# A change to a kernel

A Trainium2 kernel in raw Bass. Each change is traced through the code before it is run; then its result is given, and at the end why.

## The inputs

From the reference program:

~~~python
D_MODEL = 1024
BATCH = 1
SEQ = 256
DEPTH = 2
GRID_W = 64
CTX_LEN = 256
N_MIXERS = 2
N_ATT_LAYERS = (DEPTH + 1) // 2
N_MLSTM_LAYERS = DEPTH // 2
ATT_HEADS = 8
ATT_KV_HEADS = 2
ATT_GROUP = ATT_HEADS // ATT_KV_HEADS
ATT_HEAD_DIM = D_MODEL // ATT_HEADS
ROPE_PAIRS_PER_AXIS = ATT_HEAD_DIM // 4
ROPE_THETA = 10000.0
Q_BLOCK = 128
MLSTM_HEADS = 4
MLSTM_V_DIM = D_MODEL // MLSTM_HEADS
MLSTM_QK_DIM = MLSTM_V_DIM // 2
MLSTM_CONV_W = 3
MLSTM_CHUNK = 64
D_FF = 2816
N_MOD = 9
DEEPNORM_ALPHA = (2.0 * DEPTH) ** 0.25
DEEPNORM_BETA = (8.0 * DEPTH) ** -0.25
LN_EPS = 1e-5
RMS_EPS = 1e-6
DEPTH_2 = 1
N_HEADS = 8
HEAD_DIM = 64
V_DIM = 2 * HEAD_DIM
QK_WIDTH = N_HEADS * 2 * HEAD_DIM
ATTN_WIDTH = N_HEADS * V_DIM
SUBLN_EPS = 1e-5
LRU_WIDTH = D_MODEL
LRU_BLOCKS = 16
LRU_BLOCK_W = LRU_WIDTH // LRU_BLOCKS
CONV_WIDTH = 4
LRU_C = 8.0
N_GROUPS = 4
EXPERTS_PER_GROUP = 8
N_EXPERTS = N_GROUPS * EXPERTS_PER_GROUP
TOP_K_INNER = 2
EXPERT_FF = 512
ROUTER_BIAS_SCALE = 0.01
def setup_inputs(seed=0):
    out = dict(first_inputs(seed))
    for name, value in second_inputs(seed + 1).items():
        if name != "x":
            out[name + "_2"] = value
    return out
def setup_inputs(seed=0):
    import zlib
    import numpy as np
    out = dict(_drawn_inputs(seed))
    spreads = {}
    factors = {'att_q_gain': 8.0,
     'att_k_gain': 8.0,
     'ml_conv_b': 8.0,
     'ml_norm_g': 8.0,
     'lam_q1_2': 8.0,
     'b_rg_2': 26.897,
     'b_ig_2': 5.445,
     'b_rt_group_2': 15.097,
     'b_rt_expert_2': 9.683,
     'g_ple_2': 6.895}
    for name, (base, spread) in spreads.items():
        noise = np.random.default_rng([zlib.crc32(name.encode()), seed]).standard_normal(out[name].shape)
        drawn = base * np.exp(spread * noise) if base else spread * noise
        out[name] = __import__('jax').numpy.asarray(drawn.astype(out[name].dtype))
    for name, factor in factors.items():
        out[name] = (out[name] * factor).astype(out[name].dtype)
    return out
~~~

## The kernel

This version passes the check below. Parts that the changes do not touch are left out, as marked.

~~~python
from contextlib import ExitStack
import numpy as np
import concourse.bass as bass
from concourse import mybir
P = 128
D = 1024
KD = D // P
SEQ = 256
CTX = 256
TOK = SEQ + CTX
FF = 2816
FFB = FF // P
HALF_A, HALF_B = 12, 10
TILE = 2048
RING = 3
N_MOD = 9
# ... lines 17 to 22 stand in the diff
ATT_SCALE = 128 ** -0.5
ML_SCALE = 128 ** -0.5
DIFF_SCALE = 64 ** -0.5
LAM_INIT = 0.8 - 0.6
# ... lines 27 to 35 left out
FIRST = {}
_n = 0
for _name, _count in PLAN:
    FIRST[_name] = (_n, _n + _count)
# ... lines 40 to 47 left out
VEC_AT = {}
_n = 0
for _name, _count in VECTORS:
    VEC_AT[_name] = _n
# ... lines 52 to 58 stand in the diff
    CONST_AT[_name] = _n
    _n += _count
N_CONST = _n
KEPT_CONST = CONST_AT["cos"]
START_VEC = VEC_AT["ln_g"]
GATE_ROWS = 64
# ... lines 65 to 69 left out
AX_X = mybir.AxisListType.X
class Signal:
    def __init__(self, sem):
        self.sem, self.n = sem, 0
# ... lines 74 to 76 left out
def program(nc, stream, vec_d, const_d, x_d, p_d, ada_d, out_d):
    ctx = ExitStack()
    with ctx:
        def sb(name, shape, dt=F32):
            return ctx.enter_context(nc.sbuf_tensor(name, shape, dt))
        def sig(name):
            return Signal(ctx.enter_context(nc.semaphore(name)))
        raw = sb("raw", [P, RING, TILE])
        whi = sb("whi", [P, RING, TILE], F32R)
        wlo = sb("wlo", [P, RING, TILE], F32R)
        h = sb("h", [P, KD, TOK])
        xm = sb("xm", [P, 2, KD, TOK], F32R)
        hid = sb("hid", [P, 2, HALF_A, TOK], F32R)
        work = sb("work", [P, 12, TOK])
        tmp = sb("tmp", [P, 4, TOK])
# ... lines 92 to 94 left out
        ones_one = sb("ones_one", [P, SEQ])
# ... lines 96 to 99 left out
        small = sb("small", [P, 64])
        idx8 = sb("idx8", [P, 2, 2, 8], U32)
        bank = [ctx.enter_context(nc.psum_tensor(f"bank{i}", [P, 2, 512], F32)) for i in range(4)]
        def ps(i):
            return bank[i // 2][:, i % 2, :]
        def pair(i):
            return bank[i]
# ... lines 107 to 109 left out
        def cst(name, w, i=0):
            a = CONST_AT[name] + i * w
            return const[:, a:a + w]
        ident = cst("ident", 128)
        def mod(layer, part, s, k):
            return mods[:, s, layer, part, k:k + 1]
        landed = [ctx.enter_context(nc.semaphore(f"landed{i}")) for i in range(RING)]
        hi_done = ctx.enter_context(nc.semaphore("hi_done"))
        lo_done = ctx.enter_context(nc.semaphore("lo_done"))
        tile_used = ctx.enter_context(nc.semaphore("tile_used"))
        def each_tile(eng, t0, t1, body):
            turns = (t1 - t0) // RING
            done = 0
            if turns >= 2:
                with eng.Fori(0, turns) as i:
                    for j in range(RING):
                        body(i * RING + (t0 + j), (t0 + j) % RING, i + (t0 + j + ADA_TILES) // RING, i * RING + j)
# ... lines 127 to 143 stand in the diff
            nc.scalar.copy(whi[:, slot, :], raw[:, slot, :]).then_inc(hi_done, 1)
        def split_next(act, n, slot, turn):
            if isinstance(n, int) and n + RING >= TILES:
                act.wait_ge(tile_used, n + 1)
                return
            split_hi(act, n + RING, slot, turn + 1)
        def plain_splits(act, t0, t1):
            each_tile(act, t0, t1, lambda n, slot, turn, _: split_next(act, n, slot, turn))
        def mm3(pe, out, w_hi, w_lo, x_hi, x_lo, start):
# ... lines 153 to 160 stand in the diff
                        ready(k)
                    at = slice(k * 256 + b * P, k * 256 + b * P + P)
                    last = mm3(pe, outs[b], whi[:, slot, at], wlo[:, slot, at],
                               xm[:, 0, k, cols], xm[:, 1, k, cols], start and k == 0)
            last.then_inc(tile_used, 1)
        def t_unit(pe, n, slot, outs, blocks, fresh):
            pe.wait_ge(lo_done, n + 1)
            for t in range(blocks):
                at = slice(t * P, t * P + P)
                for k in range(KD):
                    w = slice(k * 256, k * 256 + 256)
                    start = k == 0 and t % 2 == 0 if fresh else k == 0
# ... lines 173 to 180 stand in the diff
                width = x_hi.shape[-1]
                start = first and kk == 0 and (width == TOK or ko % 2 == 0)
                return mm3(pe, outs[ko], whi[:, slot, at], wlo[:, slot, at], x_hi, x_lo, start)
            if signal is None:
# ... lines 185 to 187 left out
            else:
                for ko in range(KD):
                    for kk in range(2):
                        last = one(kk, ko)
                    if ko < KD - 1:
                        last.then_inc(signal.sem, 1)
            last.then_inc(tile_used, 1)
# ... lines 195 to 200 left out
        d_block, res = sig("d_block"), sig("res")
# ... lines 202 to 204 left out
        vlink, slink, tlink = sig("vlink"), sig("slink"), sig("tlink")
        def linked(eng, link):
            def run(ins):
                ins.then_inc(link.sem, 1)
                link.n += 1
                eng.wait_ge(link.sem, link.n)
            return run
        class Modulated:
# ... lines 213 to 216 left out
            def act(self, act):
                for k in range(KD):
                    if k >= 2:
                        act.wait_ge(xm_r.sem, self.r + k - 1)
                    for s in range(self.s):
                        at = slice(s * SEQ, s * SEQ + SEQ)
                        nc.scalar.activation(tmp[:, k % 2, at], h[:, k, at], ACT.Identity,
                                             bias=mod(self.layer, self.part, s, k),
                                             scale=mod(self.layer, self.part + 1, s, k)).then_inc(xm_f.sem, 1)
            def dve(self, dve):
                w = slice(0, self.width)
                for k in range(KD):
                    dve.wait_ge(xm_f.sem, self.f + self.s * (k + 1))
                    nc.vector.tensor_copy(xm[:, 0, k, w], tmp[:, k % 2, w]).then_inc(xm_h.sem, 1)
                    dve.wait_ge(xm_h.sem, self.h + k + 1)
                    nc.vector.tensor_tensor(xm[:, 1, k, w], tmp[:, k % 2, w], xm[:, 0, k, w].bitcast(F32),
                                            ALU.subtract).then_inc(xm_r.sem, 1)
                    nc.vector.tensor_scalar(h[:, k, w], h[:, k, w], ALPHA, None, ALU.mult).then_inc(xm_a.sem, 1)
            def ready(self, pe):
                return lambda k: pe.wait_ge(xm_r.sem, self.r + k + 1)
        class Residual:
# ... lines 238 to 240 left out
            def dve(self, dve):
                outs = d_outs(self.width)
                for ko in range(KD):
# ... lines 244 to 248 left out
                    for s in range(self.s):
                        at = slice(s * SEQ, s * SEQ + SEQ)
# ... lines 251 to 254 left out
        class LayerNorm:
# ... lines 256 to 269 left out
            def dve(self, dve):
                w = slice(0, self.width)
                dve.wait_ge(mean_done.sem, self.m + 1)
                for k in range(KD):
                    nc.vector.scalar_tensor_tensor(out=h[:, k, w], in0=ps(0)[:, w], scalar=-1.0 / D, in1=h[:, k, w],
                                                   op0=ALU.mult, op1=ALU.add).then_inc(cent.sem, 1)
                dve.wait_ge(std_done.sem, self.s + 1)
                nc.vector.reciprocal(tmp[:, 3, w], tmp[:, 2, w]).then_inc(rstd_done.sem, 1)
                dve.wait_ge(rstd_done.sem, self.r + 1)
                for k in range(KD):
                    nc.vector.tensor_tensor(h[:, k, w], h[:, k, w], tmp[:, 3, w], ALU.mult).then_inc(normed.sem, 1)
            def act(self, act):
                w = slice(0, self.width)
                for k in range(KD):
# ... lines 284 to 286 left out
                    nc.scalar.activation(tmp[:, k % 2, w], h[:, k, w], ACT.Square).then_inc(squared.sem, 1)
# ... lines 288 to 294 left out
        class RmsNorm:
# ... lines 296 to 300 left out
            def act(self, act):
                w = slice(0, SEQ)
                for k in range(KD):
                    if self.after is not None:
                        act.wait_ge(res.sem, self.after.r + k + 1)
                    if k >= 2:
                        act.wait_ge(var_step.sem, self.v + k - 1)
                    nc.scalar.activation(tmp[:, k % 2, w], h[:, k, w], ACT.Square).then_inc(squared.sem, 1)
# ... lines 309 to 311 left out
            def pe(self, pe):
                w = slice(0, SEQ)
                for k in range(KD):
# ... lines 315 to 328 stand in the diff
                        run(nc.vector.tensor_copy(xm[:, 0, k, w], out))
                        nc.vector.tensor_tensor(xm[:, 1, k, w], out, xm[:, 0, k, w].bitcast(F32),
                                                ALU.subtract).then_inc(xm_r.sem, 1)
            def ready(self, pe):
                return lambda k: pe.wait_ge(xm_r.sem, self.x + k + 1)
        def stage(t0, t1, tensor, vector, scalar):
            with nc.Block(no_gpsimd_drain=True) as block:
                @block.sync
                def _(sp):
                    load_tiles(sp, min(t0 + 2 * RING, TILES), min(t1 + 2 * RING, TILES))
                @block.gpsimd
                def _(pool):
                    split_lo(pool, min(t0 + RING, TILES), min(t1 + RING, TILES))
                @block.scalar
                def _(act):
                    scalar(act)
                @block.vector
                def _(dve):
                    vector(dve)
                @block.tensor
                def _(pe):
# ... lines 350 to 354 left out
        with nc.Block(no_gpsimd_drain=True) as block:
            @block.sync
            def _(sp):
                for slot in range(RING):
                    sp.dma_start(raw[:, slot, :], stream[slot]).then_inc(landed[slot], 16)
                with sp.Fori(1, ADA_TILES // RING) as i:
                    for slot in range(RING):
                        sp.wait_ge(ada_used.sem, (i - 1) * RING + slot + 1)
                        sp.dma_start(raw[:, slot, :], stream[i * RING + slot]).then_inc(landed[slot], 16)
                for slot in range(RING):
                    sp.wait_ge(ada_used.sem, ADA_TILES - RING + slot + 1)
                    sp.dma_start(raw[:, slot, :], stream[ADA_TILES + slot]).then_inc(landed[slot], 16)
                for slot in range(RING):
                    sp.wait_ge(lo_done, slot + 1)
                    sp.dma_start(raw[:, slot, :], stream[ADA_TILES + RING + slot]).then_inc(landed[slot], 16)
            @block.gpsimd
            def _(pool):
# ... lines 372 to 374 left out
            def _(act):
# ... lines 376 to 711 left out
            def tensor(pe):
                for d in range(t0, t1):
                    pe.wait_ge(xm_r.sem, b_r + 2 * (d - t0) + 2)
                    d_unit(pe, d, d % RING, outs, lambda kk, j=d - t0: (xm[:, 0, 2 * j + kk, w], xm[:, 1, 2 * j + kk, w]),
                           d == t0, d_block if d == t1 - 1 else None)
                ln.pe(pe)
            def scalar(act):
                plain_splits(act, t0, t1)
                ln.act(act)
            def vector(dve):
                run = linked(dve, vlink)
                for k in range(KD):
                    run(nc.vector.tensor_copy(xm[:, 0, k, w], source(k)))
                    nc.vector.tensor_tensor(xm[:, 1, k, w], source(k), xm[:, 0, k, w].bitcast(F32), ALU.subtract)\
                        .then_inc(xm_r.sem, 1)
                rs.dve(dve)
                ln.dve(dve)
            stage(t0, t1, tensor, vector, scalar)
        flat_hid = [hid[:, a, :, :].rearrange("p a b -> p (a b)") for a in range(2)]
# ... lines 731 to 849 left out
        cols_ready, select_in = sig("cols_ready"), sig("select_in")
        def mlstm_core():
# ... lines 852 to 857 left out
            select = tmp[0:GATE_ROWS, 1:3, :].rearrange("p a b -> p (a b)").rearrange("p (r c) -> p r c", r=8)
# ... lines 859 to 861 left out
            def tensor(pe):
# ... lines 863 to 865 left out
                pe.wait_ge(select_in.sem, 16)
                pe.wait_ge(cols_ready.sem, 1)
                def front(i):
# ... lines 869 to 878 left out
                    at = slice(t * P, t * P + P)
# ... lines 880 to 909 left out
                    middle(i)
                    if i >= 1:
                        back_end(i - 1)
# ... lines 913 to 919 stand in the diff
                        hd, t = items[i]
                        act.wait_ge(ml_args.sem, i + 1)
                        for back in range(2):
# ... lines 923 to 929 left out
            def vector(dve):
# ... lines 931 to 943 left out
                    run(nc.vector.tensor_tensor(work[:, 6, own], work[:, 6, own], cst("tri_f", 128), ALU.add))
# ... lines 945 to 947 left out
                def probs(i):
# ... lines 949 to 963 left out
                    nc.vector.scalar_tensor_tensor(out=work[:, 8, :], in0=work[:, 8, :], scalar=small[:, 4:5],
                                                   in1=work[:, 9, :], op0=ALU.mult, op1=ALU.add).then_inc(ml_prob.sem, 1)
                def split(i):
# ... lines 967 to 1004 left out
        lat = slice(0, SEQ)
        spare = slice(SEQ, TOK)
        g8 = work[:, 0:4, :].rearrange("p a b -> p (a b)").rearrange("p (k t) -> p k t", k=KD)
# ... lines 1008 to 1108 left out
            def tensor(pe):
                for u in range(12):
                    n = t0 + u
                    if u >= 8:
                        pe.wait_ge(qkv_evac.sem, u - 7)
                    outs = [ps(u % 8)[:, b * 256:b * 256 + 256] for b in range(2)]
                    if u < 8:
                        c_unit(pe, n, n % RING, outs, lat)
                    else:
                        t_unit(pe, n, n % RING, outs, 2, False)
# ... lines 1119 to 1135 left out
                def evacuate(u):
                    dve.wait_ge(tile_used, t0 + u + 1)
                    if u < 8:
                        dst = [(dq if u < 4 else dk)[a][:, 2 * (u % 4):2 * (u % 4) + 2, :] for a in range(2)]
                    else:
                        dst = [dv[a][:, :, (u - 8) * 256:(u - 8) * 256 + 256] for a in range(2)]
                    src = ps(u % 8).rearrange("p (a b) -> p a b", a=2)
                    run(nc.vector.tensor_copy(dst[0], src))
                    nc.vector.tensor_tensor(dst[1], src, dst[0].bitcast(F32), ALU.subtract).then_inc(qkv_evac.sem, 1)
# ... lines 1145 to 1163 left out
        def diff_attention():
# ... lines 1165 to 1237 left out
            def vector(dve):
# ... lines 1239 to 1246 left out
                            run(nc.vector.tensor_tensor(own, own, cst("tri_f", 128), ALU.add))
# ... lines 1248 to 1257 left out
                for i in range(8):
# ... lines 1259 to 1275 left out
                    src = ps(4).rearrange("p (a b) -> p a b", a=2)
                    run(nc.vector.tensor_copy(pt[0], src))
                    nc.vector.tensor_tensor(pt[1], src, pt[0].bitcast(F32), ALU.subtract).then_inc(s["df_split"], 1)
# ... lines 1279 to 1281 left out
        def mix():
# ... lines 1283 to 1302 left out
            def scalar(act):
                plain_splits(act, t0, t1)
            def vector(dve):
# ... lines 1306 to 1311 left out
                dve.wait_ge(tile_used, t0 + 4)
                for k in range(KD):
                    run(nc.vector.tensor_tensor(i8[:, k, :], i8[:, k, :], high[k], ALU.mult))
                dve.wait_ge(tile_used, t0 + 8)
# ... lines 1316 to 1321 left out
                rs.dve(dve)
            stage(t0, t1, tensor, vector, scalar)
        route = work[:, 8, 0:128].rearrange("p (t c) -> p t c", t=2)
# ... lines 1325 to 1342 stand in the diff
                    a = small[:, 20 * t:20 * t + 20]
                    act.wait_ge(rt_max.sem, 2 * t + 1)
                    nc.scalar.activation(a[:, 12:16], route[:, t, 0:4], ACT.Exp, bias=a[:, 8:9], accum_out=a[:, 9:10])\
                        .then_inc(rt_exp.sem, 1)
                    act.wait_ge(rt_max.sem, 2 * t + 2)
# ... lines 1348 to 1354 stand in the diff
                    idx_f = a[:, 16:18]
                    idx = r[:, 56:64].bitcast(U32)
                    run(nc.vector.tensor_tensor(r[:, 0:36], ps(2)[:, t * 256:t * 256 + 36], v("b_rt", 0, 36), ALU.add))
# ... lines 1358 to 1382 left out
                    for g in range(GROUPS):
                        last = nc.vector.tensor_scalar(comb[:, t, 8 * g:8 * g + 8], r[:, 40:48], r[:, 48 + g:49 + g], None,
                                                       ALU.mult)
                        if not (t == 1 and g == GROUPS - 1):
                            run(last)
# ... lines 1388 to 1397 stand in the diff
            outs = d_outs(SEQ)
            eh = [flat_hid[a][:, 0:8 * SEQ].rearrange("p (b k t) -> p b k t", b=2, k=4) for a in range(2)]
            def up_tile(e, j):
                return t0 + j if isinstance(e, int) and e == 0 else e * 6 + (t0 - 2 + j)
            def down_tile(e, j):
                return e * 6 + (t0 + 8 + j) if not (isinstance(e, int) and e == EXPERTS - 1) else t1 - 2 + j
            def up_slot(first, j):
                return (t0 + j) % RING if first else (t0 - 2 + j) % RING
            def down_slot(last, j):
                return (t1 - 2 + j) % RING if last else (t0 + 8 + j) % RING
            def turn(n_expr_base, e):
                return e * 2 + (n_expr_base + ADA_TILES) // RING
            def over_experts(eng, up, down):
                up(0, 0)
                with eng.Fori(0, (EXPERTS - 2) // 2) as i:
                    for b in (1, 0):
                        e = i * 2 + (1 if b else 2)
                        up(e, b)
                        down(i * 2 + (0 if b else 1), 1 - b)
# ... lines 1417 to 1423 stand in the diff
                    if not first:
                        pe.wait_ge(ex_r.sem, e * 4)
                    pe.matmul(ps(3)[:, lat], ones_one[0:EXPERTS, 0:P], comb_e, start=True, stop=True)\
                        .then_inc(ex_spread.sem, 1)
                    for j in range(4):
# ... lines 1429 to 1447 stand in the diff
                        n = up_tile(e, j)
                        base = t0 + j if first else t0 - 2 + j
                        split_next(act, n, base % RING, turn(base, e))
                        act.wait_ge(tile_used, n + 1)
# ... lines 1452 to 1455 left out
                def down(e, b):
                    last = isinstance(e, int) and e == EXPERTS - 1
                    for j in range(2):
                        n = down_tile(e, j)
                        if last:
                            split_next(act, n, n % RING, (n + ADA_TILES) // RING)
                        else:
# ... lines 1463 to 1469 stand in the diff
                def weigh(e):
                    nc.vector.tensor_scalar(comb_e, comb_t, ident[0:EXPERTS, e:e + 1] if isinstance(e, int)
                                            else const[0:EXPERTS, bass.ds(e, 1)], None, ALU.mult).then_inc(ex_weight.sem, 1)
                def up(e, b):
                    for j in range(4):
# ... lines 1475 to 1484 left out
                        nc.vector.tensor_copy(eh[0][:, b, j, :], work[:, 4 + j % 2, lat]).then_inc(ex_h.sem, 1)
                        dve.wait_ge(ex_h.sem, e * 4 + (j + 1))
                        nc.vector.tensor_tensor(eh[1][:, b, j, :], work[:, 4 + j % 2, lat], eh[0][:, b, j, :].bitcast(F32),
# ... lines 1488 to 1501 stand in the diff
        def ple():
            t0, t1 = FIRST["ple"]
            rms = RmsNorm("g_ple")
            b_res = res.take(KD)
            outs = d_outs(SEQ)
            p_raw = work[:, 10, :].rearrange("p (k t) -> p k t", k=2)
            def tensor(pe):
                pe.wait_ge(p_split.sem, 1)
                d_unit(pe, t0, t0 % RING, outs, lambda kk: (xm[:, 0, kk, spare], xm[:, 1, kk, spare]), True)
                rms.pe(pe)
                for u in range(4):
                    n = t0 + 1 + u
                    c_unit(pe, n, n % RING, [ps(u)[:, b * 256:b * 256 + 256] for b in range(2)], lat,
                           rms.ready(pe) if u == 0 else None)
            def scalar(act):
# ... lines 1517 to 1519 left out
                for u in range(4):
                    n = t0 + 1 + u
                    split_next(act, n, n % RING, (n + ADA_TILES) // RING)
                    act.wait_ge(tile_used, n + 1)
                    nc.scalar.activation(g8[:, 2 * u:2 * u + 2, :],
                                         ps(u).rearrange("p (a b) -> p a b", a=2), ACT.Sigmoid).then_inc(ple_gate.sem, 1)
            def vector(dve):
# ... lines 1527 to 1532 left out
                for k in range(KD):
# ... lines 1534 to 1536 left out
                    nc.vector.tensor_tensor(h[:, k, lat], h[:, k, lat], g8[:, k, :], ALU.add).then_inc(res.sem, 1)
            stage(t0, t1, tensor, vector, scalar)
        def last_norm():
            rms = RmsNorm("g_final")
            def scalar(act):
                rms.act(act)
                act.wait_ge(out_ready.sem, 1)
                act.dma_start(out_d, work[:, 0:KD, lat]).then_inc(out_sent.sem, 16)
                act.wait_ge(out_sent.sem, 16)
            def vector(dve):
                rms.dve(dve, split=False)
                nc.vector.tensor_copy(small[:, 0:1], small[:, 1:2]).then_inc(out_ready.sem, 1)
# ... lines 1549 to 1571 left out
def pack_stream(a):
# ... lines 1573 to 1578 left out
    def columns(w, first=0, count=None):
# ... lines 1580 to 1585 left out
        at = slice(j * P, j * P + P)
        add(column_tile(np.concatenate([w_gate[:, at], w_up[:, at]], axis=1), slice(0, 256)))
    def ffn(w_in, w_out):
        for first, count in ((0, HALF_A), (HALF_A, HALF_B)):
# ... lines 1590 to 1615 left out
    for g, name in enumerate(("w_rg_2", "w_ig_2")):
        for b in range(16):
            at = slice(b % 2 * 64, b % 2 * 64 + 64)
# ... lines 1619 to 1642 left out
def pack_vectors(a):
# ... lines 1644 to 1653 left out
    parts = {
# ... lines 1655 to 1663 left out
        "b_rt": np.tile(np.concatenate([a["b_rt_group_2"].reshape(-1), a["b_rt_expert_2"].reshape(-1)]), (P, 1)),
    }
    return np.ascontiguousarray(np.concatenate([parts[name] for name, _ in VECTORS], axis=1))
def pack_constants():
# ... lines 1668 to 1672 left out
    select = np.zeros((P, 8, P), np.float32)
    for hd in range(4):
        select[hd, hd], select[32 + hd, 4 + hd] = 1.0, 1.0
    parts = {
# ... lines 1677 to 1682 stand in the diff
    import concourse.bacc as bacc
    from concourse.bass_utils import run_bass_kernel_spmd
    a = {name: np.asarray(x) for name, x in inputs.items()}
    arrays = {
# ... lines 1687 to 1700 left out
~~~

## The check

Each version is built for the chip and then run in the instruction-level simulator with its race detector on. The run must end, and the outputs must be finite and agree with the reference within bounds. A version can fail by a data race, a semaphore race, a deadlock, NaN or inf, wrong values, a read of memory that it has not written, or a refusal by the build. The simulator fills memory that was never written with NaN and refuses most reads of bytes that still belong to an earlier tile.

## Change 1, to the kernel above

~~~diff
--- before.py
+++ after.py
@@ -17,6 +17,7 @@
 ADA_TILES = 2 * N_MOD * D // 256
 ADA_GROUP = 12
 EXPERTS, GROUPS, PER_GROUP, EFF = 32, 4, 8, 512
+FEW = 0
 FFN_TILES = FFB + FFB // 2
 ALPHA = (2.0 * 2) ** 0.25
 LN_EPS, RMS_EPS, SUBLN_EPS = 1e-5, 1e-6, 1e-5
@@ -52,7 +53,7 @@
     _n += _count
 N_VEC = _n
 CONSTS = [("ident", 128), ("tri_f", 128), ("tri_b", 128), ("iota", 8),
-          ("cos", SEQ), ("sin", SEQ), ("swap", 128), ("select", 8 * 128)]
+          ("cos", SEQ), ("sin", SEQ), ("swap", 128), ("select", 8 * 128), ("slots", 4 * P)]
 CONST_AT = {}
 _n = 0
 for _name, _count in CONSTS:
@@ -127,17 +128,35 @@
                 done = turns * RING
             for n in range(t0 + done, t1):
                 body(n, n % RING, (n + ADA_TILES) // RING, n - t0)
+        lo_half = ctx.enter_context(nc.semaphore("lo_half"))
+        SHARED, SHARED_END = FIRST["experts"][0] + RING, FIRST["experts"][1]
+        HALF = TILE // 2
+        def ranges(t0, t1):
+            cuts = [t0, min(max(SHARED, t0), t1), min(max(SHARED_END, t0), t1), t1]
+            return [(cuts[i], cuts[i + 1], i == 1) for i in range(3) if cuts[i] < cuts[i + 1]]
         def load_tiles(sp, t0, t1):
-            def load(n, slot, turn, _):
-                sp.wait_ge(lo_done, n - (RING - 1))
-                sp.dma_start(raw[:, slot, :], stream[n + ADA_TILES]).then_inc(landed[slot], 16)
-            each_tile(sp, t0, t1, load)
+            for a, b, shared in ranges(t0 - RING, t1 - RING):
+                def load(m, slot, turn, _, shared=shared):
+                    sp.wait_ge(lo_done, m + 1)
+                    if shared:
+                        sp.wait_ge(lo_half, m - (SHARED - 1))
+                    sp.dma_start(raw[:, slot, :], stream[m + (ADA_TILES + RING)]).then_inc(landed[slot], 16)
+                each_tile(sp, a, b, load)
         def split_lo(pool, t0, t1):
-            def lo(n, slot, turn, _):
-                pool.wait_ge(hi_done, n + 1)
-                nc.gpsimd.tensor_tensor(wlo[:, slot, :], raw[:, slot, :], whi[:, slot, :].bitcast(F32),
-                                        ALU.subtract).then_inc(lo_done, 1)
-            each_tile(pool, t0, t1, lo)
+            for a, b, shared in ranges(t0, t1):
+                def lo(n, slot, turn, _, part=slice(HALF if shared else 0, TILE)):
+                    pool.wait_ge(hi_done, n + 1)
+                    nc.gpsimd.tensor_tensor(wlo[:, slot, part], raw[:, slot, part], whi[:, slot, part].bitcast(F32),
+                                            ALU.subtract).then_inc(lo_done, 1)
+                each_tile(pool, a, b, lo)
+        def split_half(dve, m, slot):
+            dve.wait_ge(hi_done, m + 1)
+            nc.vector.tensor_tensor(wlo[:, slot, 0:HALF], raw[:, slot, 0:HALF], whi[:, slot, 0:HALF].bitcast(F32),
+                                    ALU.subtract).then_inc(lo_half, 1)
+        def tile_ready(pe, n, shared=False):
+            pe.wait_ge(lo_done, n + 1)
+            if shared:
+                pe.wait_ge(lo_half, n - (SHARED - 1))
         def split_hi(act, n, slot, turn):
             act.wait_ge(tile_used, n - (RING - 1))
             act.wait_ge(landed[slot], turn * 16 + 16)
@@ -153,8 +172,8 @@
             pe.matmul(out, w_hi, x_hi, start=start, stop=False, skip_group_check=True)
             pe.matmul(out, w_hi, x_lo, start=False, stop=False, skip_group_check=True)
             return pe.matmul(out, w_lo, x_hi, start=False, stop=True, skip_group_check=True)
-        def c_unit(pe, n, slot, outs, cols=slice(0, TOK), ready=None, start=True):
-            pe.wait_ge(lo_done, n + 1)
+        def c_unit(pe, n, slot, outs, cols=slice(0, TOK), ready=None, start=True, shared=False):
+            tile_ready(pe, n, shared)
             for b in range(2):
                 for k in range(KD):
                     if ready is not None and b == 0:
@@ -173,8 +192,8 @@
                     last = mm3(pe, outs[t], xm[:, 0, k, at], xm[:, 1, k, at],
                                whi[:, slot, w], wlo[:, slot, w], start)
             last.then_inc(tile_used, 1)
-        def d_unit(pe, n, slot, outs, xs, first, signal=None):
-            pe.wait_ge(lo_done, n + 1)
+        def d_unit(pe, n, slot, outs, xs, first, signal=None, shared=False):
+            tile_ready(pe, n, shared)
             def one(kk, ko):
                 at = slice(kk * D + ko * P, kk * D + ko * P + P)
                 x_hi, x_lo = xs(kk)
@@ -315,14 +334,14 @@
                     pe.wait_ge(squared.sem, self.q + k + 1)
                     pe.matmul(ps(1)[:, w], ones_one[:, 0:P], tmp[:, k % 2, w], start=(k == 0),
                               stop=(k == KD - 1)).then_inc(var_step.sem, 1)
-            def dve(self, dve, split=True):
+            def dve(self, dve, split=True, keep=False):
                 w = slice(0, SEQ)
                 run = linked(dve, vlink)
                 dve.wait_ge(std_done.sem, self.s + 1)
                 nc.vector.reciprocal(tmp[:, 3, w], tmp[:, 2, w]).then_inc(rstd_done.sem, 1)
                 dve.wait_ge(rstd_done.sem, self.r + 1)
                 for k in range(KD):
-                    out = tmp[:, k % 2, w] if split else work[:, k, w]
+                    out = g8[:, k, :] if keep else tmp[:, k % 2, w] if split else work[:, k, w]
                     run(nc.vector.scalar_tensor_tensor(out=out, in0=h[:, k, w], scalar=v(self.gain, k),
                                                        in1=tmp[:, 3, w], op0=ALU.mult, op1=ALU.mult))
                     if split:
@@ -913,7 +932,7 @@
                 back_end(n_items - 1)
             def scalar(act):
                 act.dma_start(tmp[0:GATE_ROWS, 1:3, :].rearrange("p a b -> p (a b)"),
-                              const_d[0:GATE_ROWS, CONST_AT["select"]:N_CONST]).then_inc(select_in.sem, 16)
+                              const_d[0:GATE_ROWS, CONST_AT["select"]:CONST_AT["slots"]]).then_inc(select_in.sem, 16)
                 act.wait_ge(cols_ready.sem, 1)
                 for i in range(n_items + 1):
                     if i < n_items:
@@ -1325,18 +1344,66 @@
         comb = work[:, 8, 128:192].rearrange("p (t c) -> p t c", t=2)
         comb_t, comb_e = work[0:EXPERTS, 9, 0:256], work[0:EXPERTS, 9, 256:512]
         rt_max, rt_exp, rt_comb, rt_turned = sig("rt_max"), sig("rt_exp"), sig("rt_comb"), sig("rt_turned")
+        rows_of = [flat_hid[a][:, 0:2 * D].rearrange("p (t d) -> p t d", t=2) for a in range(2)]
+        gx = [flat_hid[a][:, 2 * D:2 * D + KD * 4 * P].rearrange("p (k s) -> p k s", k=KD) for a in range(2)]
+        slot_rows = xm[:, 1, 4:8, spare]
+        slot_cols = xm[:, 0, 4:8, spare]
+        slot_weight = work[:, 8, 192:320]
+        before = work[:, 11, 0:P]
+        slot_base = work[:, 10, 0:4 * P:P]
+        largest = idx8[0:1, 0, 0, 0:1]
+        def chosen(t):
+            return route[:, t, 48:52]
+        def slot_of(t, g):
+            return xm[:, 1, 4 + 2 * t + g // 2, SEQ + g % 2 * P:SEQ + g % 2 * P + P]
+        tok_turned, tok_split, slot_mask, slot_count, slot_made, slot_turned, gather_step, gathered, slots_in = (
+            sig(n) for n in ("tok_turned", "tok_split", "slot_mask", "slot_count", "slot_made", "slot_turned",
+                             "gather_step", "gathered", "slots_in"))
         def router():
             t0, t1 = FIRST["router"]
             rms = RmsNorm("g_moe")
             def tensor(pe):
                 rms.pe(pe)
                 pe.wait_ge(xm_r.sem, rms.x + KD)
+                for t in range(2):
+                    for k in range(KD):
+                        last = pe.transpose(ps(4 + 2 * t + k // 4)[:, k % 4 * P:k % 4 * P + P], g8[:, k, t * P:t * P + P], ident)
+                last.then_inc(tok_turned.sem, 1)
                 t_unit(pe, t0, t0 % RING, [ps(2)[:, 0:256], ps(2)[:, 256:512]], 2, False)
                 pe.wait_ge(rt_comb.sem, 1)
                 for t in range(2):
                     last = pe.transpose(ps(3)[0:EXPERTS, t * P:t * P + P], comb[:, t, :], ident)
                 last.then_inc(rt_turned.sem, 1)
+                pe.wait_ge(slot_mask.sem, 1)
+                for t in range(2):
+                    for u in range(t + 1):
+                        pe.matmul(ps(1)[:, t * 4:t * 4 + 4], before[:, :] if u == t else ones_one[:, 0:P], chosen(u),
+                                  start=(u == 0), stop=(u == t))
+                for u in range(2):
+                    last = pe.matmul(ps(1)[:, 8:12], ones_one[:, 0:P], chosen(u), start=(u == 0), stop=(u == 1))
+                last.then_inc(slot_count.sem, 1)
+                pe.wait_ge(slot_made.sem, 1)
+                for g in range(GROUPS):
+                    for t in range(2):
+                        pe.matmul(ps(0)[:, 32 * g:32 * g + 32], slot_of(t, g).bitcast(F32), comb[:, t, :],
+                                  start=(t == 0), stop=(t == 1))
+                for g in range(GROUPS):
+                    for t in range(2):
+                        last = pe.transpose(ps(2 + g // 2)[:, g % 2 * 256 + t * P:g % 2 * 256 + t * P + P],
+                                            slot_of(t, g).bitcast(F32), ident)
+                last.then_inc(slot_turned.sem, 1)
+                pe.wait_ge(tok_split.sem, 2)
+                for k in range(KD):
+                    if k >= 4:
+                        pe.wait_ge(gathered.sem, k - 3)
+                    for t in range(2):
+                        for a in range(2):
+                            last = pe.matmul(ps(4 + k % 4), rows_of[a][:, t, k * P:k * P + P],
+                                             slot_rows[:, 2 * t:2 * t + 2, :], start=(t == 0 and a == 0),
+                                             stop=(t == 1 and a == 1))
+                    last.then_inc(gather_step.sem, 1)
             def scalar(act):
+                act.dma_start(work[:, 10, :], const_d[:, CONST_AT["slots"]:CONST_AT["slots"] + 4 * P]).then_inc(slots_in.sem, 16)
                 rms.act(act)
                 split_next(act, t0, t0 % RING, (t0 + ADA_TILES) // RING)
                 for t in range(2):
@@ -1348,7 +1415,13 @@
                     nc.scalar.activation(a[:, 10:11], a[:, 1:2], ACT.Exp, bias=a[:, 8:9]).then_inc(rt_exp.sem, 1)
             def vector(dve):
                 run = linked(dve, vlink)
-                rms.dve(dve)
+                rms.dve(dve, keep=True)
+                dve.wait_ge(tok_turned.sem, 1)
+                for t in range(2):
+                    src = pair(2 + t)[:, :, :].rearrange("p a b -> p (a b)")
+                    run(nc.vector.tensor_copy(rows_of[0][:, t, :], src))
+                    nc.vector.tensor_tensor(rows_of[1][:, t, :], src, rows_of[0][:, t, :].bitcast(F32), ALU.subtract)\
+                        .then_inc(tok_split.sem, 1)
                 dve.wait_ge(tile_used, t1)
                 for t in range(2):
                     a, r, iota = small[:, 20 * t:20 * t + 20], route[:, t, :], cst("iota", 8)
@@ -1388,10 +1461,34 @@
                 last.then_inc(rt_comb.sem, 1)
                 dve.wait_ge(rt_turned.sem, 1)
                 run(nc.vector.tensor_copy(comb_t, ps(3)[0:EXPERTS, 0:256]))
+                nc.vector.tensor_scalar(before[:, :], cst("tri_f", 128), -1.0, None, ALU.is_lt).then_inc(slot_mask.sem, 1)
+                dve.wait_ge(slot_count.sem, 1)
+                dve.wait_ge(slots_in.sem, 16)
+                for t in range(2):
+                    a = small[:, 20 * t:20 * t + 20]
+                    run(nc.vector.tensor_tensor(a[:, 0:4], ps(1)[:, t * 4:t * 4 + 4], slot_base, ALU.add))
+                    run(nc.vector.tensor_tensor(a[:, 4:8], a[:, 0:4], chosen(t), ALU.mult))
+                    run(nc.vector.tensor_reduce(a[:, 8:9], a[:, 4:8], AX_X, ALU.add))
+                    run(nc.vector.tensor_scalar(slot_rows[:, 2 * t:2 * t + 2, :],
+                                                work[:, 10, :].rearrange("p (a b) -> p a b", a=2), a[:, 8:9], None,
+                                                ALU.is_equal))
+                run(nc.vector.tensor_reduce(small[:, 62:63], ps(1)[:, 8:12], AX_X, ALU.max))
+                run(nc.vector.tensor_copy(largest, small[0:1, 62:63]))
+                nc.vector.tensor_copy(small[:, 63:64], small[:, 62:63]).then_inc(slot_made.sem, 1)
+                dve.wait_ge(slot_turned.sem, 1)
+                run(nc.vector.tensor_copy(slot_weight, ps(0)[:, 0:128]))
+                run(nc.vector.tensor_copy(slot_cols, pair(1)[:, :, :].rearrange("p a (g t) -> p (a g) t", g=2)))
+                for k in range(KD):
+                    dve.wait_ge(gather_step.sem, k + 1)
+                    run(nc.vector.tensor_copy(gx[0][:, k, :], ps(4 + k % 4)))
+                    nc.vector.tensor_tensor(gx[1][:, k, :], ps(4 + k % 4), gx[0][:, k, :].bitcast(F32), ALU.subtract)\
+                        .then_inc(gathered.sem, 1)
             stage(t0, t1, tensor, vector, scalar)
         ex_weight, ex_spread, ex_gate, ex_f, ex_h, ex_r, acc_clear = (
             sig(n) for n in ("ex_weight", "ex_spread", "ex_gate", "ex_f", "ex_h", "ex_r", "acc_clear"))
         ex_scaled = sig("ex_scaled")
+        sp_gate, sp_f, sp_t, sp_h, sp_r, y_split, scattered = (
+            sig(n) for n in ("sp_gate", "sp_f", "sp_t", "sp_h", "sp_r", "y_split", "scattered"))
         def experts():
             t0, t1 = FIRST["experts"]
             rs = Residual(t1, None, 0, SEQ)
@@ -1417,7 +1514,10 @@
                 up(EXPERTS - 1, 1)
                 down(EXPERTS - 2, 0)
                 down(EXPERTS - 1, 1)
-            def tensor(pe):
+            def half_after(dve, n, slot):
+                if not (isinstance(n, int) and n + RING >= t1):
+                    split_half(dve, n + RING, slot)
+            def dense_pe(pe):
                 def up(e, b):
                     first = isinstance(e, int) and e == 0
                     pe.wait_ge(ex_weight.sem, e + 1)
@@ -1429,19 +1529,20 @@
                         slot = up_slot(first, j)
                         if not (first and j < RING):
                             pe.wait_ge(ex_f.sem, e * 4 + (j - RING + 1))
-                        c_unit(pe, up_tile(e, j), slot, [ps(bank_of(j, b))[:, c * 256:c * 256 + 256] for c in range(2)], lat)
+                        c_unit(pe, up_tile(e, j), slot, [ps(bank_of(j, b))[:, c * 256:c * 256 + 256] for c in range(2)], lat,
+                               shared=not (first and j < RING))
                 def down(e, b):
                     last = isinstance(e, int) and e == EXPERTS - 1
                     pe.wait_ge(ex_r.sem, e * 4 + 4)
                     for j in range(2):
                         d_unit(pe, down_tile(e, j), down_slot(last, j), outs,
                                lambda kk: (eh[0][:, b, 2 * j + kk, :], eh[1][:, b, 2 * j + kk, :]), False,
-                               d_block if last and j == 1 else None)
+                               d_block if last and j == 1 else None, shared=True)
                 pe.wait_ge(acc_clear.sem, 1)
                 over_experts(pe, up, down)
             def bank_of(j, b):
                 return j % RING
-            def scalar(act):
+            def dense_act(act):
                 def up(e, b):
                     first = isinstance(e, int) and e == 0
                     for j in range(4):
@@ -1463,7 +1564,7 @@
                             base = t0 + 8 + j
                             split_next(act, n, base % RING, turn(base, e))
                 over_experts(act, up, down)
-            def vector(dve):
+            def dense_dve(dve):
                 for b in range(4):
                     last = nc.vector.memset(ps(4 + b), 0.0)
                 last.then_inc(acc_clear.sem, 1)
@@ -1488,14 +1589,177 @@
                                                 ALU.subtract).then_inc(ex_r.sem, 1)
                         if j == 0 and not (isinstance(e, int) and e == EXPERTS - 1):
                             weigh(e + 1)
+                        half_after(dve, up_tile(e, j), up_slot(isinstance(e, int) and e == 0, j))
+                def down(e, b):
+                    for j in range(2):
+                        half_after(dve, down_tile(e, j), down_slot(isinstance(e, int) and e == EXPERTS - 1, j))
                 weigh(0)
-                up(0, 0)
-                with dve.Fori(0, (EXPERTS - 2) // 2) as i:
-                    for b in (1, 0):
-                        up(i * 2 + (1 if b else 2), b)
-                up(EXPERTS - 1, 1)
+                over_experts(dve, up, down)
                 rs.dve(dve)
-            stage(t0, t1, tensor, vector, scalar)
+            xh = [xm[:, a, 0:4, spare] for a in range(2)]
+            def acc(g, half):
+                return ps(4 + 2 * (g % 2) + half)
+            def over_slots(eng, up_down, down_last):
+                up_down(0, 0, 0)
+                for g in range(GROUPS):
+                    with eng.Fori(0, 3) as i:
+                        for b in (1, 0):
+                            up_down(i * 2 + (PER_GROUP * g + (1 if b else 2)), b, g)
+                    up_down(PER_GROUP * g + 7, 1, g)
+                    if g + 1 < GROUPS:
+                        up_down(PER_GROUP * (g + 1), 0, g + 1)
+                down_last(EXPERTS - 1)
+            def starts_group(e):
+                return isinstance(e, int) and e % PER_GROUP == 0
+            def sparse_pe(pe):
+                def up(e, b, g, j):
+                    first = isinstance(e, int) and e == 0
+                    n, slot = up_tile(e, j), up_slot(first, j)
+                    tile_ready(pe, n, not (first and j < RING))
+                    if not (first and j < 2):
+                        pe.wait_ge(sp_f.sem, e * 4 + (j - 1))
+                    for k in range(KD):
+                        at, w = slice(g * P, g * P + P), slice(k * 256, k * 256 + 256)
+                        last = mm3(pe, ps(j % 2)[:, 0:256], gx[0][:, k, at], gx[1][:, k, at],
+                                   whi[:, slot, w], wlo[:, slot, w], k == 0)
+                    last.then_inc(tile_used, 1)
+                def turn_hidden(e, b, j):
+                    pe.wait_ge(sp_f.sem, e * 4 + (j + 1))
+                    if not (isinstance(e, int) and e == 0 and j == 0):
+                        pe.wait_ge(sp_r.sem, e * 4 + j)
+                    pe.transpose(ps(2)[:, 0:P], work[:, 11, (j % 2) * P:(j % 2) * P + P], ident).then_inc(sp_t.sem, 1)
+                def down(e, b, g, j):
+                    last_e = isinstance(e, int) and e == EXPERTS - 1
+                    n, slot = down_tile(e, j), down_slot(last_e, j)
+                    if j == 0:
+                        pe.wait_ge(sp_r.sem, e * 4 + 4)
+                        if g >= 2:
+                            pe.wait_ge(acc_clear.sem, g)
+                    tile_ready(pe, n, True)
+                    for kk in range(2):
+                        for half in range(2):
+                            w = slice(kk * D + half * 512, kk * D + half * 512 + 512)
+                            x = slice(b * P, b * P + P)
+                            last = mm3(pe, acc(g, half), xh[0][:, 2 * j + kk, x], xh[1][:, 2 * j + kk, x],
+                                       whi[:, slot, w], wlo[:, slot, w], False)
+                    last.then_inc(tile_used, 1)
+                def up_down(e, b, g):
+                    gd = g - 1 if starts_group(e) else g
+                    up(e, b, g, 0)
+                    up(e, b, g, 1)
+                    turn_hidden(e, b, 0)
+                    up(e, b, g, 2)
+                    turn_hidden(e, b, 1)
+                    up(e, b, g, 3)
+                    turn_hidden(e, b, 2)
+                    if gd >= 0:
+                        down(e - 1, 1 - b, gd, 0)
+                    turn_hidden(e, b, 3)
+                    if gd >= 0:
+                        down(e - 1, 1 - b, gd, 1)
+                def down_last(e):
+                    down(e, 1, GROUPS - 1, 0)
+                    down(e, 1, GROUPS - 1, 1)
+                pe.wait_ge(acc_clear.sem, 1)
+                over_slots(pe, up_down, down_last)
+                for g in range(GROUPS):
+                    pe.wait_ge(y_split.sem, g + 1)
+                    for ko in range(KD):
+                        out = ps(ko // 2)[:, ko % 2 * SEQ:ko % 2 * SEQ + SEQ]
+                        for a in range(2):
+                            last = pe.matmul(out, gx[a][:, 2 * g + ko // 4, ko % 4 * P:ko % 4 * P + P], slot_cols[:, g, :],
+                                             start=(g == 0 and a == 0 and ko % 2 == 0), stop=(g == GROUPS - 1 and a == 1),
+                                             skip_group_check=True)
+                last.then_inc(scattered.sem, 1)
+            def sparse_act(act):
+                def after(n, base, e):
+                    split_next(act, n, base % RING, turn(base, e) if not isinstance(e, int) else (n + ADA_TILES) // RING)
+                def up_down(e, b, g):
+                    first = isinstance(e, int) and e == 0
+                    for j in range(4):
+                        n = up_tile(e, j)
+                        act.wait_ge(tile_used, n + 1)
+                        if not (first and j < 2):
+                            act.wait_ge(sp_f.sem, e * 4 + (j - 1))
+                        nc.scalar.activation(work[:, 10, (j % 2) * P:(j % 2) * P + P], ps(j % 2)[:, 0:P], ACT.Silu)\
+                            .then_inc(sp_gate.sem, 1)
+                        after(n, t0 + j if first else t0 - 2 + j, e)
+                    if not first:
+                        for j in range(2):
+                            after(down_tile(e - 1, j), t0 + 8 + j, e - 1)
+                def down_last(e):
+                    for j in range(2):
+                        after(down_tile(e, j), t1 - 2 + j, e)
+                over_slots(act, up_down, down_last)
+            def sparse_dve(dve):
+                run = linked(dve, vlink)
+                for b in range(4):
+                    last = nc.vector.memset(ps(4 + b), 0.0)
+                last.then_inc(acc_clear.sem, 1)
+                def weighted(e, g, j):
+                    dve.wait_ge(sp_gate.sem, e * 4 + (j + 1))
+                    if not (isinstance(e, int) and e == 0 and j < 2):
+                        dve.wait_ge(sp_t.sem, e * 4 + (j - 1))
+                    c = weight_col(e, g)
+                    nc.vector.scalar_tensor_tensor(out=work[:, 11, (j % 2) * P:(j % 2) * P + P],
+                                                   in0=work[:, 10, (j % 2) * P:(j % 2) * P + P], scalar=c,
+                                                   in1=ps(j % 2)[:, P:2 * P], op0=ALU.mult, op1=ALU.mult).then_inc(sp_f.sem, 1)
+                def weight_col(e, g):
+                    at = e + 32 * g
+                    return slot_weight[:, at:at + 1] if isinstance(e, int) else slot_weight[:, bass.ds(at, 1)]
+                def evacuate(e, b, j):
+                    dve.wait_ge(sp_t.sem, e * 4 + (j + 1))
+                    x = slice(b * P, b * P + P)
+                    nc.vector.tensor_copy(xh[0][:, j, x], ps(2)[:, 0:P]).then_inc(sp_h.sem, 1)
+                    dve.wait_ge(sp_h.sem, e * 4 + (j + 1))
+                    nc.vector.tensor_tensor(xh[1][:, j, x], ps(2)[:, 0:P], xh[0][:, j, x].bitcast(F32), ALU.subtract)\
+                        .then_inc(sp_r.sem, 1)
+                def up_down(e, b, g):
+                    first = isinstance(e, int) and e == 0
+                    for j in range(4):
+                        weighted(e, g, j)
+                        if j >= 1:
+                            evacuate(e, b, j - 1)
+                        half_after(dve, up_tile(e, j), up_slot(first, j))
+                    if first:
+                        evacuate(e, b, 3)
+                        return
+                    half_after(dve, down_tile(e - 1, 0), down_slot(False, 0))
+                    evacuate(e, b, 3)
+                    half_after(dve, down_tile(e - 1, 1), down_slot(False, 1))
+                    if starts_group(e):
+                        finish_group(g - 1, down_tile(e - 1, 1) + 1)
+                def finish_group(g, used):
+                    dve.wait_ge(tile_used, used)
+                    for half in range(2):
+                        run(nc.vector.tensor_copy(work[:, 2 * g + half, :], acc(g, half)))
+                        if g < 2:
+                            last = nc.vector.memset(acc(g, half), 0.0)
+                            if half == 0:
+                                run(last)
+                    if g < 2:
+                        last.then_inc(acc_clear.sem, 1)
+                def down_last(e):
+                    finish_group(GROUPS - 1, t1)
+                over_slots(dve, up_down, down_last)
+                for g in range(GROUPS):
+                    y = work[:, 2 * g:2 * g + 2, :]
+                    run(nc.vector.tensor_copy(gx[0][:, 2 * g:2 * g + 2, :], y))
+                    nc.vector.tensor_tensor(gx[1][:, 2 * g:2 * g + 2, :], y, gx[0][:, 2 * g:2 * g + 2, :].bitcast(F32),
+                                            ALU.subtract).then_inc(y_split.sem, 1)
+                dve.wait_ge(scattered.sem, 1)
+                for ko in range(KD):
+                    run(nc.vector.tensor_tensor(h[:, ko, lat], h[:, ko, lat],
+                                                ps(ko // 2)[:, ko % 2 * SEQ:ko % 2 * SEQ + SEQ], ALU.add))
+            def either(eng, sparse, dense):
+                size = eng.value_load(largest, min_val=0, max_val=SEQ)
+                with eng.If(size < FEW + 1):
+                    sparse(eng)
+                with eng.Else():
+                    dense(eng)
+                eng.nop()
+            stage(t0, t1, lambda pe: either(pe, sparse_pe, dense_pe), lambda dve: either(dve, sparse_dve, dense_dve),
+                  lambda act: either(act, sparse_act, dense_act))
         p_in, p_split, ple_gate, ple_mul = sig("p_in"), sig("p_split"), sig("ple_gate"), sig("ple_mul")
         out_ready, out_sent = sig("out_ready"), sig("out_sent")
         x_sq = sig("x_sq")
@@ -1677,6 +1941,7 @@
         "ident": np.eye(P), "tri_f": np.where(i[None, :] <= i[:, None], 0.0, MASKED),
         "tri_b": np.where(i[None, :] >= i[:, None], 0.0, MASKED), "iota": np.tile(np.arange(8.0), (P, 1)),
         "cos": np.cos(ang), "sin": sign * np.sin(ang), "swap": np.eye(P)[i ^ 32], "select": select.reshape(P, -1),
+        "slots": np.tile(np.arange(4.0 * P), (P, 1)),
     }
     return np.ascontiguousarray(np.concatenate([parts[name] for name, _ in CONSTS], axis=1).astype(np.float32))
 def kernel(**inputs):
~~~

### Trace

1. Inventory, in diff order.
- `FEW = 0`: a threshold.
- `CONSTS` gains `slots`, 512 columns after `select`.
- Loader and splitter: new semaphore `lo_half`. For tiles SHARED..SHARED_END the pool splits columns 1024:2048 of `wlo` and DVE's `split_half` splits 0:1024.
- `c_unit`, `d_unit`: `tile_ready` may also wait on `lo_half`.
- `RmsNorm.dve`: `keep` writes `g8`.
- mLSTM `select` DMA: its end becomes `CONST_AT["slots"]`.
- Router: names over `flat_hid`, `xm`, `work`, `idx8`; PE, ACT and DVE steps in banks 0 to 7.
- Experts: the old bodies become `dense_*` with DVE half splits; new `sparse_*`; `either` branches on `largest`.
- `pack_constants`: `slots` data.

2. `select`. The DMA copies 8*128 = 1024 columns into `tmp[0:64, 1:3]`, 2*512 = 1024. With the end at `CONST_AT["slots"]` the width remains 1024. `KEPT_CONST` stops at `cos`, so the new constant adds nothing to the kept part. This closes.

3. Tile stream. Let the experts start at T; t1 = T + 192 (32 experts of 6 tiles), SHARED = T+3. The router stage splits low parts up to tile T+2, all unshared, full width. The experts stage starts at T+3, shared through T+191, then T+192 to T+194 at full width. DVE's `half_after` for tile n handles n+3: `up(0,0)` gives T+3..T+6. For expert 31, up tiles T+184..T+187 give T+187..T+190; `down(30)` is T+188, T+189, giving T+191 and then T+192, which `n + RING >= t1` skips. That is 189 increments in tile order, the number of shared tiles. PE waits `lo_half >= n - (SHARED - 1)`: tile T+3 needs 1, tile T+191 needs 189. The counts agree.

4. Can a half split overwrite `wlo` in use, or can `raw` be reloaded early? `split_half` waits `hi_done >= m+1`, and `split_hi` for m first waited `tile_used >= m-2`, so tile m-3 was consumed. The load into that slot waits both `lo_done >= m+1` and `lo_half`. No hazard there.

5. Does DVE hang in the dense loop on `hi_done` for n+3? That needs ACT's `split_next` for n, which needs `tile_used` for n from PE. DVE processes up(e) first, then down(e-1), the same order as PE and ACT through `over_experts`. For a middle trip, e = 5, up tile j = 0 is T+28; its half split is T+31, after DVE has produced that tile's `ex_r`. PE's own waits for T+28 concern halves split three tiles earlier. No cycle appears in the printed lines.

6. Router data. `g8` is written through `run` on each k before `xm_r`, and PE transposes after `xm_r` reaches KD. Banks 4 to 7 are read by DVE after `tok_turned`; PE rewrites them only after `tok_split >= 2`. Gather k=4 reuses bank 4 after `gathered >= 1`; k=7 waits 4. Bank 1 counts are read before `slot_made`; PE then writes banks 0, 2 and 3, and bank 3's `comb_t` read preceded `slot_mask`. `slot_base` and the iota row come from the DMA waited by `slots_in >= 16`. `before` and `chosen` are written before `slot_mask`. The one-hot columns 48:52 are those read as `r[:, 48 + g:49 + g]`. All ordered.

7. Which branch runs? `largest` is the maximum of four group counts from `ps(1)[:, 8:12]`. The one-hots choose one group for each of 256 tokens, so the maximum is at least 64. The test `size < FEW + 1` is `size < 1`, false. Every engine takes `dense`. The sparse bodies are still built by Python, first, because `sparse(eng)` is called under `eng.If`.

8. Does building an untaken body leave host state behind? `linked` says `ins.then_inc(link.sem, 1)`, `link.n += 1`, `eng.wait_ge(link.sem, link.n)`. `link.n` is a Python count; the increment is a machine event. `sparse_dve` opens with `run = linked(dve, vlink)`, the shared link. Counting calls to `run`: `finish_group(0)` and `(1)` make copy, memset, copy, 3 each, so 6; `(2)` and `(3)` make 2 each, so 4; the y split makes 4; the final residual loop makes 8. None sits inside the `Fori` bodies, where `starts_group` is false. Total 22.

9. So after the experts stage is built `vlink.n` is N+22, where the semaphore held N after the router. The dense branch performs none of those 22 increments: printed `dense_dve` uses `ex_*`, `acc_clear` and `lo_half`. Lines of `Residual.dve` are left out, but any `run` there would raise count and semaphore together and leave the gap at 22. `either` ends with `eng.nop()` and restores nothing.

10. Who meets the gap? `ple` builds `RmsNorm("g_ple")`, and `last_norm` calls `rms.dve(dve, split=False)`. Printed `RmsNorm.dve` runs `run = linked(dve, vlink)`, then `run(nc.vector.scalar_tensor_tensor(...))`. Taking no extra `run` between, the first one raises the semaphore to N+1, then DVE waits for N+23. Could another engine supply 22? Every printed user of `vlink` is DVE, and DVE itself is stopped at the wait. The Trainium skill's hang guide names an unsatisfiable semaphore wait as a kernel-level hang, and this is one.

11. The opposite imbalance in the sparse path (`res`, `d_block` not raised) exists only on an untaken branch here.

12. Weighing: the race suspicions in the tile ring and router closed with explicit waits. The 22-count gap on `vlink` needs no particular schedule: the dense branch is certain, and the next linked DVE instruction after the experts should stop for ever. Build refusal of a new operand remains a small possibility. The forecast is a hang after the expert stage.

Verdict before the run: it deadlocks (chance of passing: 4 in 100).

### Result

The version deadlocked.

~~~text
DeadlockException: Deadlock detected!
simulate(): machine quiescent with 19 timeline(s) still parked — deadlock:
  core 0 I-23698: parked on SemWait { wait: SyncWait { sync_type: semaphore, id: 103, ant_name: Some("hi_done"), wait_mode: sem_ge_imm, wait_value: Some(397), wait_reg: None }, receive_overhead_ns: 35 }
  core 0 I-23705: parked on SemWait { wait: SyncWait { sync_type: semaphore, id: 105, ant_name: Some("tile_used"), wait_mode: sem_ge_imm, wait_value: Some(394), wait_reg: None }, receive_overhead_ns: 4 }
  core 0 I-23742: parked on SemWait { wait: SyncWait { sync_type: semaphore, id: 124, ant_name: Some("vlink"), wait_mode: sem_ge_imm, wait_value: Some(712), wait_reg: None }, receive_overhead_ns: 7 }
[cut]
~~~

## Trying a fix

Steps 8 to 10 found it: the `vlink` wait for 712 counts the untaken `sparse_dve`'s 22 calls; `hi_done` 397 and `tile_used` 394 are downstream. Repair needs a branch-private link; likewise step 11's missing `res` increments are supplied by the eight final additions.

~~~diff
--- before.py
+++ after.py
@@ -1488,6 +1488,6 @@
             sig(n) for n in ("ex_weight", "ex_spread", "ex_gate", "ex_f", "ex_h", "ex_r", "acc_clear"))
         ex_scaled = sig("ex_scaled")
-        sp_gate, sp_f, sp_t, sp_h, sp_r, y_split, scattered = (
-            sig(n) for n in ("sp_gate", "sp_f", "sp_t", "sp_h", "sp_r", "y_split", "scattered"))
+        sp_gate, sp_f, sp_t, sp_h, sp_r, y_split, scattered, sp_link = (
+            sig(n) for n in ("sp_gate", "sp_f", "sp_t", "sp_h", "sp_r", "y_split", "scattered", "sp_link"))
         def experts():
             t0, t1 = FIRST["experts"]
@@ -1693,5 +1693,5 @@
                 over_slots(act, up_down, down_last)
             def sparse_dve(dve):
-                run = linked(dve, vlink)
+                run = linked(dve, sp_link)
                 for b in range(4):
                     last = nc.vector.memset(ps(4 + b), 0.0)
@@ -1750,6 +1750,6 @@
                 dve.wait_ge(scattered.sem, 1)
                 for ko in range(KD):
-                    run(nc.vector.tensor_tensor(h[:, ko, lat], h[:, ko, lat],
-                                                ps(ko // 2)[:, ko % 2 * SEQ:ko % 2 * SEQ + SEQ], ALU.add))
+                    nc.vector.tensor_tensor(h[:, ko, lat], h[:, ko, lat],
+                                            ps(ko // 2)[:, ko % 2 * SEQ:ko % 2 * SEQ + SEQ], ALU.add).then_inc(res.sem, 1)
             def either(eng, sparse, dense):
                 size = eng.value_load(largest, min_val=0, max_val=SEQ)
~~~

Building the sparse body no longer moves `vlink.n`, so the first linked instruction after the experts waits for a count that DVE really reaches. The dense branch keeps its instructions. One more semaphore is taken, which should fit. The `res` change lies in the untaken branch, so this run does not exercise it. A second fault hidden behind the hang, in the last two stages or the final values, is the remaining risk; a pass is likely. Chance of passing: 85 in 100.

The patched version passed the check.

The run confirms the dense path once the untaken sparse branch counts on its own link; `sp_link` itself was never exercised, and the version was not run on a chip. The patch cures the fault and gives up nothing of the change. The sparse branch stayed unrun, so the `res` hunk is unproven, and its eight increments guess at left-out `Residual` lines. `d_block` stays unraised there. Matching increments in `dense_dve` would also have closed the gap.

## Why change 1 failed

Python traces both branches of `either`, but each engine executes one. A host count shared with later code must therefore advance by what the executed branch raises; the rule comes from `linked`.

Before the change the experts stage had no such branch, so no increment was traced there on a path that could go unexecuted.

A chip would hang too: the Trainium skill's hang guide lists unsatisfiable semaphore waits as a cause.

The trace in hindsight. The forecast was right, and steps 8 to 10 decided it by setting the host count against the machine increments. The patched version's pass bears that out.

Step 7 rests partly on left-out routing lines for the one-hot columns, and steps 9 and 10 on left-out lines of `Residual` and `ple`. The message settles that a wait on `vlink` stops, but not which instruction it is.

Of step 11's imbalance, the patched version adds `res` increments to the sparse branch and leaves `d_block` unraised. Whether either matters depends on left-out lines, and with `FEW = 0` the run took the dense branch.

To carry over. When a change traces two runtime branches in Python, check that every host-side semaphore count shared with later code advances by the number of increments the executed branch really makes, or give the branch its own semaphore.
